# A change to a kernel

A Trainium2 kernel in Tile. Each change is traced through the code before it is run; then its result is given, and at the end why.

## The inputs

From the reference program:

~~~python
D_MODEL = 1024
BATCH = 1
SEQ = 1024
DEPTH = 1
HEAD_DIM = 64
N_ATTN_HEADS = 16
D_ATTN = N_ATTN_HEADS * HEAD_DIM
N_RWKV_HEADS = D_MODEL // HEAD_DIM
D_RWKV = N_RWKV_HEADS * HEAD_DIM
ROPE_DIM = HEAD_DIM // 4
ROPE_THETA = 500000.0
DILATED_GROUPS = ((128, 1), (512, 4), (2048, 16))
BLOCK = 128
DECAY_LORA = 64
ICLR_LORA = 64
GATE_LORA = 128
D_FF = -(-8 * D_MODEL // (3 * 256)) * 256
RMS_EPS = 1e-6
GN_EPS = 64e-5
N_BRANCHES = 2
D_SHIFTED = 3 * D_RWKV + DECAY_LORA + ICLR_LORA + GATE_LORA
D_IN_PROJ = 3 * D_ATTN + D_SHIFTED + N_BRANCHES * D_MODEL
kernel_name = "hybrid_dilated_attn_rwkv7_block"
_drawn_inputs = setup_inputs
def setup_inputs(seed: int = 0) -> dict:
    key = jax.random.key(seed)
    ks = jax.random.split(key, 22)
    f32 = jnp.float32
    L = DEPTH
    def nrm(k, shape, scale):
        return jax.random.normal(k, shape, f32) * scale
    return {
        "x": nrm(ks[0], (BATCH, SEQ, D_MODEL), 1.0),
        "norm_mix_g": 1.0 + nrm(ks[1], (L, D_MODEL), 0.02),
        "w_in": nrm(ks[2], (L, D_MODEL, D_IN_PROJ), D_MODEL ** -0.5),
        "shift_mu": jax.random.uniform(ks[3], (L, D_SHIFTED), f32),
        "decay_w0": jax.random.uniform(ks[4], (L, D_RWKV), f32, -6.0, 1.0),
        "decay_w2": nrm(ks[5], (L, DECAY_LORA, D_RWKV), 0.1 * DECAY_LORA ** -0.5),
        "iclr_a0": nrm(ks[6], (L, D_RWKV), 0.1),
        "iclr_a2": nrm(ks[7], (L, ICLR_LORA, D_RWKV), 0.1 * ICLR_LORA ** -0.5),
        "gate_g2": nrm(ks[8], (L, GATE_LORA, D_RWKV), GATE_LORA ** -0.5),
        "k_k": 0.85 + nrm(ks[9], (L, D_RWKV), 0.02),
        "k_a": 1.0 + nrm(ks[10], (L, D_RWKV), 0.02),
        "r_k": nrm(ks[11], (L, N_RWKV_HEADS, HEAD_DIM), 0.1),
        "ln_x_w": 1.0 + nrm(ks[12], (L, D_RWKV), 0.02),
        "ln_x_b": nrm(ks[13], (L, D_RWKV), 0.02),
        "proj_attn": nrm(ks[14], (L, D_ATTN, D_MODEL), D_ATTN ** -0.5),
        "proj_rwkv": nrm(ks[15], (L, D_RWKV, D_MODEL), D_RWKV ** -0.5),
        "w_out": nrm(ks[16], (L, D_MODEL, D_MODEL), D_MODEL ** -0.5),
        "norm_ffn_g": 1.0 + nrm(ks[17], (L, D_MODEL), 0.02),
        "ffn_w_gate": nrm(ks[18], (L, D_MODEL, D_FF), D_MODEL ** -0.5),
        "ffn_w_up": nrm(ks[19], (L, D_MODEL, D_FF), D_MODEL ** -0.5),
        "ffn_w_down": nrm(ks[20], (L, D_FF, D_MODEL), D_FF ** -0.5),
        "norm_final_g": 1.0 + nrm(ks[21], (D_MODEL,), 0.02),
    }
def setup_inputs(seed=0):
    import zlib
    import numpy as np
    out = dict(_drawn_inputs(seed))
    spreads = {}
    factors = {'norm_mix_g': 4.18,
     'decay_w2': 64.0,
     'iclr_a0': 4.132,
     'iclr_a2': 4.331,
     'k_k': 200.0,
     'k_a': 8.0,
     'ln_x_w': 200.0,
     'ln_x_b': 200.0,
     'norm_ffn_g': 31.512,
     'norm_final_g': 20.729}
    for name, (base, spread) in spreads.items():
        noise = np.random.default_rng([zlib.crc32(name.encode()), seed]).standard_normal(out[name].shape)
        drawn = base * np.exp(spread * noise) if base else spread * noise
        out[name] = __import__('jax').numpy.asarray(drawn.astype(out[name].dtype))
    for name, factor in factors.items():
        out[name] = (out[name] * factor).astype(out[name].dtype)
    return out
~~~

## The kernel

This version passes the check below. Parts that the changes do not touch are left out, as marked.

~~~python
from contextlib import ExitStack
import numpy as np
import concourse.bass as bass
import concourse.tile as tile
from concourse import mybir
from concourse.masks import make_identity
F32 = mybir.dt.float32
F32R = mybir.dt.float32r
BF16 = mybir.dt.bfloat16
AF = mybir.ActivationFunctionType
ALU = mybir.AluOpType
PSUM = bass.MemoryType.PSUM
P = 128
S = 1024
DM = 1024
KT = DM // P
NH = 16
HD = 64
NPAIR = NH // 2
HALF = 512
NF = 2816 // P
L = 64
NCH = HALF // L
NEG = -1.0e30
UNITS = ((0, 0), (1, 0), (0, 1), (1, 1))
LAG = 2
SOFT = 24 + 4 * LAG + 16
EG = 1.0
S0 = 0.3
# ... lines 30 to 36 stand in the diff
    half = 8
    inv = np.float32(500000.0) ** (-np.arange(half, dtype=np.float32) * np.float32(2.0 / 16))
    ang = np.arange(S, dtype=np.float32)[:, None] * inv.astype(np.float32)[None, :]
    cos, sin = np.cos(ang).astype(np.float32).T, np.sin(ang).astype(np.float32).T
    rc = np.ones((P, S), np.float32)
    rs = np.zeros((P, S), np.float32)
    for h in range(2):
        o = h * HD
        rc[o : o + 8] = cos
        rc[o + 8 : o + 16] = cos
        rs[o : o + 8] = -sin
        rs[o + 8 : o + 16] = sin
    d = 7 * P + np.arange(P)[:, None] - np.arange(S)[None, :]
# ... lines 50 to 70 left out
VECS = [
    ("norm_mix_g", 0, 8), ("shift_mu", 8, 26), ("decay_w0", 34, 8), ("iclr_a0", 42, 8),
    ("k_k", 50, 8), ("k_a", 58, 8), ("r_k", 66, 8), ("ln_x_w", 74, 8), ("ln_x_b", 82, 8),
# ... lines 74 to 77 left out
def chain_of(gens):
    for g in gens:
        yield from g
def mixed(*jobs):
    live = [[g, (e - s) / n, s + 0.5 * (e - s) / n] for g, n, s, e in jobs]
    while live:
# ... lines 84 to 90 left out
        yield j[0]
def run(*jobs, first_only=False):
    n = jobs[0][1]
    for g in mixed(*jobs):
        if g is jobs[0][0]:
            n -= 1
            if first_only and n == 0:
                return
class K:
    def __init__(self, ctx, tc, a):
# ... lines 101 to 104 left out
        self.dram = pool("dram", 1, space=bass.MemoryType.DRAM)
        self.hp = pool("h", 1)
        self.psg_ctx = ExitStack()
        self.psg = self.psg_ctx.enter_context(tc.tile_pool(name="psg", bufs=2, space=PSUM, reuse_waits="tile"))
    def setup(self, n0):
        nc, a = self.nc, self.a
        self.xt = [n0.tile([P, DM], F32, tag="xt", name=f"xt{i}", bufs=8) for i in range(8)]
        for i in range(4):
            nc.sync.dma_start(self.xt[i], a["x"][0, i * P : (i + 1) * P, :])
# ... lines 114 to 120 left out
        self.oka = self.const.tile([P, 8], F32, name="oka")
        nc.scalar.preload_act_table_set("sqrt_and_others")
        for names, eng in ((VECS[:1], nc.sync), (VECS[1:], nc.gpsimd)):
            rows = self.wp.tile([P, P], F32, tag="wraw", name=f"rows{len(names)}", bufs=3)
            nc.vector.memset(rows, 0.0)
            for n, o, c in names:
                src = a[n].rearrange("l (c p) -> (l c) p", p=P) if n != "r_k" else a[n].rearrange(
                    "l (c x) d -> (l c) (x d)", x=2)
                eng.dma_start(rows[o : o + c, :], src)
# ... lines 130 to 133 left out
        self.w_lora = self.weights(a["w_in"][0][:, C_LORA : C_LORA + P], "lora")
        for i in range(4, 8):
            nc.sync.dma_start(self.xt[i], a["x"][0, i * P : (i + 1) * P, :])
        mu = self.vec[:, 8:34]
        nc.vector.tensor_scalar(out=self.omu, in0=mu, scalar1=-1.0, scalar2=1.0, op0=ALU.mult, op1=ALU.add)
        ka = self.vec[:, V0["k_a"] : V0["k_a"] + 8]
        nc.vector.tensor_scalar(out=self.oka, in0=ka, scalar1=-1.0, scalar2=1.0, op0=ALU.mult, op1=ALU.add)
    def v(self, name, i):
        o = V0[name] + i
        return self.vec[:, o : o + 1]
    def rstd(self, pool, src, name):
        nc = self.nc
        junk = pool.tile([P, DM], F32, tag="nj", name=f"nj_{name}", bufs=1)
        st = pool.tile([P, 2], F32, tag="nst", name=f"nst_{name}", bufs=4)
        nc.scalar.activation(junk, src, AF.Square, accum_out=st[:, 0:1])
        nc.scalar.activation(st[:, 0:1], st[:, 0:1], AF.Sqrt, bias=self.eps[:, 0:1], scale=1.0 / DM)
# ... lines 150 to 153 left out
    def to_features(self, xs, dst, half, gname, psum):
        nc = self.nc
        hi, lo = dst
        for f in range(KT):
            pt = psum.tile([P, HALF], F32, tag="tr", name=f"trf_{gname}_{half}_{f}")
            for j in range(4):
                nc.tensor.transpose(pt[:, j * P : (j + 1) * P], xs[j][:, f * P : (f + 1) * P], self.ident)
# ... lines 161 to 164 left out
    def weights(self, src, name, lo_eng=None, pools=None):
        nc = self.nc
        src = src.rearrange("(k p) m -> p k m", p=P)
# ... lines 168 to 185 left out
    def gemm_steps(self, w, act, half, name, psum=None):
        nc = self.nc
        hi, lo = act[half]
        pg = (psum or self.psg).tile([P, HALF], F32, tag="g", name=f"pg_{name}_{half}")
# ... lines 190 to 198 left out
    def first_norm(self):
        nc, tc = self.nc, self.tc
        self.h = []
        with tc.tile_pool(name="n0", bufs=1) as pool, tc.tile_pool(name="n0p", bufs=3, space=PSUM) as ps:
            self.setup(pool)
            for half in range(2):
                xs = []
                for j in range(4):
                    i = half * 4 + j
                    xt = self.xt[i]
# ... lines 209 to 213 left out
    def attention(self, oa, fill, ob, pb):
        nc, tc, a = self.nc, self.tc, self.a
        with ExitStack() as ctx:
# ... lines 217 to 230 left out
            for pr in range(NPAIR):
                if pr + 1 < NPAIR:
                    ms = fill.get(pr, ())
# ... lines 234 to 239 left out
    def attn_gemm(self, pr):
        nc, sb, ps, h = self.nc, self.sb, self.ps, self.h
# ... lines 242 to 247 left out
                pt = ps.tile([P, HALF], F32, tag="pt", name=f"ptv{pr}_{u}", bufs=2)
# ... lines 249 to 256 left out
        for u in range(2):
            pg = yield from self.later(self.gemm_steps(w, h, u, f"v{pr}"), put)
# ... lines 259 to 263 left out
    def later(self, g, f):
# ... lines 265 to 272 left out
    def attn_qk(self, pr, kind, off):
        nc, sb, h, stk = self.nc, self.sb, self.h, self.stk
        w_in = self.a["w_in"][0]
        w = self.weights(w_in[:, off + pr * P : off + (pr + 1) * P], f"{kind}{pr}", nc.gpsimd)
        for u in range(2):
            nm = f"{kind}{pr}_{u}"
            cs = slice(u * HALF, (u + 1) * HALF)
            pg = yield from self.gemm_steps(w, h, u, nm)
# ... lines 281 to 292 left out
            for hh in range(2):
# ... lines 294 to 300 left out
                if kind == "q":
                    s2 = sb.tile([P, HALF], F32R, tag=f"sx{hh}", name=f"sx_{nm}_{hh}", bufs=3)
# ... lines 303 to 307 left out
    def attn_scores(self, pr, g, hh):
        nc, sb, ps, nbias, stk = self.nc, self.sb, self.ps, self.nbias, self.stk
        nm = f"{pr}_{g}_{hh}"
        probs = self.probs[pr, g, hh] = []
        for j in range(4):
# ... lines 313 to 319 left out
            for b in range(g + 1):
                n = min(HALF, nk - b * HALF)
                sc = ps.tile([P, HALF], F32, tag="sc", name=f"sc{nm}_{j}_{b}", bufs=3)
                kk = stk[pr, "k", hh, b][:, :n]
# ... lines 324 to 326 left out
                nc.vector.tensor_tensor_reduce(
                    out=pb[:, b * HALF : b * HALF + n], in0=sc[:, :n], in1=nbias[:, bo : bo + n],
                    scale=1.0, scalar=(3.0e38 if last is None else last), op0=ALU.add, op1=ALU.min,
# ... lines 330 to 339 left out
    def attn_values(self, pr, g, hh, oa):
        nc, sb, ps = self.nc, self.sb, self.ps
        nm = f"{pr}_{g}_{hh}"
        probs, vt = self.probs[pr, g, hh], self.vt[pr]
        if hh == 0:
            self.ob[g] = sb.tile([P, HALF], F32, tag="ob", name=f"ob{pr}_{g}", bufs=2)
        ob = self.ob[g]
# ... lines 347 to 349 left out
        for kb in range(nkb + LAG):
            if kb < nkb:
                j0 = max(0, kb - 4 * g)
                c0 = j0 * P
                pt = ps.tile([P, HALF], F32, tag="pt", name=f"pt{nm}_{kb}", bufs=2)
# ... lines 355 to 358 left out
                nc.scalar.copy(ph[:, c0:], pt[:, c0:])
# ... lines 360 to 366 left out
            yield
        A = hh * HD
        nc.scalar.copy(ob[A : A + HD], po[HD:P])
        nc.vector.tensor_tensor(out=ob[A : A + HD], in0=po[0:HD], in1=ob[A : A + HD], op=ALU.add)
        if hh == 1:
            nc.sync.dma_start(oa[pr * P : (pr + 1) * P, g * HALF : (g + 1) * HALF], ob)
    def attn_soft(self, pr, oa):
        for i, (g, hh) in enumerate(UNITS):
# ... lines 375 to 377 left out
            elif pr + 1 < NPAIR:
# ... lines 379 to 381 left out
            jobs = [(self.attn_values(pr, g, hh, oa), nv, 0.0, 1.0)]
            if nxt:
                jobs.append((nxt, 4, s0, e0))
            yield from mixed(*jobs)
    def shifted(self, sb, pg, i, u, prev, tag, nm, bufs):
        nc = self.nc
        tmp = self.wp.tile([P, HALF + 1], F32, tag="sh", name=f"sh_{nm}", bufs=2)
        if u == 0:
            nc.vector.memset(tmp[:, 0:1], 0.0)
        else:
            nc.vector.tensor_copy(tmp[:, 0:1], prev[:, HALF : HALF + 1])
        nc.scalar.activation(tmp[:, 1:], pg, AF.Copy, scale=self.v("shift_mu", i))
        xm = sb.tile([P, HALF], F32, tag=tag, name=f"xm_{nm}", bufs=bufs)
        nc.vector.scalar_tensor_tensor(out=xm, in0=pg, scalar=self.omu[:, i : i + 1], in1=tmp[:, 0:HALF],
                                       op0=ALU.mult, op1=ALU.add)
        return xm, tmp
    def lora(self, sd, ad, gd):
        nc, a, h, sb = self.nc, self.a, self.h, self.rb
        w_in = a["w_in"][0]
        R = (slice(0, HD), slice(HD, P))
        w2, g2 = (sb.tile([P, DM], F32, tag="uv", name=n, bufs=2) for n in ("w2", "g2"))
# ... lines 403 to 405 left out
        whh = sb.tile([P, 2, DM], F32R, tag="ab", name="whh", bufs=2)
        wll = sb.tile([P, DM], F32R, tag="bk", name="wll", bufs=1)
        ghi, glo = (sb.tile([P, DM], F32R, tag="bkt", name=n, bufs=2) for n in ("ghi", "glo"))
        for i, A in enumerate(R):
            for B in R:
                nc.scalar.copy(whh[B, i, :], w2[A])
            nc.vector.tensor_tensor(out=wll[A], in0=w2[A], in1=whh[A, i, :], op=ALU.subtract)
        nc.scalar.copy(ghi, g2)
        nc.vector.tensor_tensor(out=glo, in0=g2, in1=ghi, op=ALU.subtract)
        la, gl = [], []
        for dst, nm, c0, i, tag in ((la, "lora", C_LORA, 24, "rk"), (gl, "glo", C_GLO, 25, "tt")):
            w = self.w_lora if dst is la else self.weights(w_in[:, c0 : c0 + P], nm)
            prev = None
            for u in range(2):
                pg = yield from self.gemm_steps(w, h, u, nm)
                xm, prev = self.shifted(sb, pg, i, u, prev, tag, f"{nm}{u}", 2)
                x2 = sb.tile([P, 2, HALF], F32R, tag=("aab" if dst is la else "sv"), name=f"{nm}x{u}", bufs=2)
                if dst is la:
                    nc.scalar.activation(xm[R[0]], xm[R[0]], AF.Tanh)
                    for j, (A, B) in enumerate((R, R[::-1])):
                        nc.scalar.copy(x2[A, j, :], xm[A])
                        nc.vector.tensor_tensor(out=x2[B, j, :], in0=xm[A], in1=x2[A, j, :], op=ALU.subtract)
                else:
                    nc.scalar.activation(xm, xm, AF.Sigmoid)
                    nc.scalar.copy(x2[:, 0, :], xm)
                    nc.vector.tensor_tensor(out=x2[:, 1, :], in0=xm, in1=x2[:, 0, :], op=ALU.subtract)
                dst.append(x2)
                yield
        n = 0
        for pr in range(NPAIR):
            ms = slice(pr * P, (pr + 1) * P)
            for u in range(2):
                cs = slice(u * HALF, (u + 1) * HALF)
                x, y = la[u], gl[u]
                for kind, dst, bias, parts in (
                    ("w", sd, "decay_w0", ((whh[:, 0, ms], x[:, 0, :]), (wll[R[0], ms], x[R[0], 0, :]))),
                    ("a", ad, "iclr_a0", ((whh[:, 1, ms], x[:, 1, :]), (wll[R[1], ms], x[R[1], 1, :]))),
                    ("g", gd, None, ((ghi[:, ms], y[:, 0, :]), (ghi[:, ms], y[:, 1, :]), (glo[:, ms], y[:, 0, :]))),
                ):
                    pg = self.rp.tile([P, HALF], F32, tag=("pm", "lv", "pm", "st")[n % 4], name=f"pl{kind}{pr}_{u}",
                                      bufs=2 - n % 2)
                    for i, (lhs, rhs) in enumerate(parts):
                        nc.tensor.matmul(pg, lhs, rhs, start=(i == 0), stop=(i == len(parts) - 1))
                    t = sb.tile([P, HALF], F32, tag=("am", "gg", "sy", "sg")[n % 4], name=f"lt{kind}{pr}_{u}", bufs=1)
                    if bias:
                        self.last_sigmoid = nc.scalar.activation(t, pg, AF.Sigmoid, bias=self.v(bias, pr))
                    else:
                        nc.vector.tensor_copy(t, pg)
                    nc.sync.dma_start(dst[ms, cs], t)
                    n += 1
                yield
    def rwkv(self, sd, ad, gd, ob, first, fill):
        nc, tc, a = self.nc, self.tc, self.a
        with ExitStack() as ctx:
            pool = lambda n, b, **k: ctx.enter_context(tc.tile_pool(name=n, bufs=b, reuse_waits="tile", **k))
            self.rc, self.rb = pool("rc", 1), pool("rb", 1)
            self.rp = pool("rp", 1, space=PSUM)
            self.gmask = self.rc.tile([P, P], F32, name="gmask")
            self.bones = self.rc.tile([P, P], F32R, name="bones")
            self.cent = self.rc.tile([P, P], F32, name="cent")
            self.reset = self.rc.tile([P, HALF], BF16, name="reset")
            self.off16 = self.rc.tile([P, L], F32, name="off16")
            nc.sync.dma_start(self.gmask, a["c_gmask"])
            nc.sync.dma_start(self.cent, a["c_bones"])
            nc.gpsimd.dma_start(self.reset, a["c_reset"])
            nc.sync.dma_start(self.off16, a["c_off16"])
            nc.vector.tensor_copy(self.bones, self.cent)
            nc.vector.scalar_tensor_tensor(out=self.cent, in0=self.cent, scalar=-1.0 / HD, in1=self.ident,
                                           op0=ALU.mult, op1=ALU.add)
# ... lines 475 to 498 stand in the diff
                    jobs.append((self.rwkv_pre(n + 1), 11, 0.0, 1.0))
                if n + 2 < N:
                    jobs.append((self.rwkv_feat(n + 2, dd), 3, 0.4, 1.0))
                run(*jobs)
    def rwkv_gemm(self, pr, kinds):
        nc, a, sb = self.nc, self.a, self.rb
        h = self.h
        for kind in kinds:
            i0 = {"r": 0, "k": 8, "v": 16}[kind]
            c0 = C_SH + (i0 + pr) * P
            w = self.weights(a["w_in"][0][:, c0 : c0 + P], f"s{kind}{pr}", nc.gpsimd)
# ... lines 510 to 517 stand in the diff
        c0 = C_GA + m * P
        w = self.weights(self.a["w_in"][0][:, c0 : c0 + P], f"sg{m}", nc.gpsimd)
        for u in range(2):
            pg = yield from self.gemm_steps(w, self.h, u, f"sg{m}")
            t = self.wp.tile([P, HALF], F32, tag="sh", name=f"gt{m}_{u}", bufs=2)
            nc.scalar.copy(t, pg)
            nc.sync.dma_start(self.gates[m * P : (m + 1) * P, u * HALF : (u + 1) * HALF], t)
            yield
    def head_sums(self, src, nm):
        nc, sb = self.nc, self.rb
        hi = sb.tile([P, HALF], F32R, tag="hsh", name=f"hsh_{nm}", bufs=1)
        lo = sb.tile([P, HALF], F32R, tag="hsl", name=f"hsl_{nm}", bufs=1)
        nc.scalar.copy(hi, src)
        nc.vector.tensor_tensor(out=lo, in0=src, in1=hi, op=ALU.subtract)
        pss = self.rp.tile([P, HALF], F32, tag="st", name=f"pm{nm}", bufs=1)
        nc.tensor.matmul(pss, self.bones, hi, start=True, stop=False)
        nc.tensor.matmul(pss, self.bones, lo, start=False, stop=True)
        return pss
    def rsqrt(self, x, nm):
        nc, sb = self.nc, self.rb
        y = sb.tile([P, HALF], F32, tag="hsh", name=f"rq_{nm}", bufs=1)
        t = sb.tile([P, HALF], F32, tag="hsl", name=f"rt_{nm}", bufs=1)
        nc.scalar.activation(y, x, AF.Ln)
        nc.scalar.activation(y, y, AF.Exp, scale=-0.5)
# ... lines 542 to 564 stand in the diff
        A_.activation(pt[:, :, 1:], ch(sg), AF.Exp, scale=-DECAY)
# ... lines 566 to 582 stand in the diff
        yield
# ... lines 584 to 602 stand in the diff
            STT(out=ab[A, :, hh, 0, :], in0=ch(kk)[A], scalar=-1.0, in1=pt[A, :, 0:L], op0=ALU.mult, op1=ALU.mult)
            TT(out=ab[A, :, hh, 1, :], in0=ch(r)[A], in1=pt[A, :, 1:], op=ALU.mult)
            TT(out=bk[A, :, hh, :], in0=ch(at)[A], in1=ch(pi)[A], op=ALU.mult)
            TT(out=bk[A, :, 1 - hh, :], in0=ch(k)[A], in1=ch(pi)[A], op=ALU.mult)
        yield
        aab = f("aab", 2, [P, NCH, 2, L])
        for q in range(2):
            q4 = slice(4 * q, 4 * q + 4)
            gs = [pm(f"g{q}{hh}", [P, 4, P]) for hh in range(2)]
            for j in range(4):
                for hh, A, _ in heads:
                    T_.matmul(gs[hh][:, j, :], bk[A, 4 * q + j].rearrange("p i t -> p (i t)"),
                              ab[A, 4 * q + j, hh].rearrange("p i t -> p (i t)"), start=True, stop=True)
            m4 = self.gmask.unsqueeze(1).broadcast_to([P, 4, P])
            for hh, A, B in heads:
                TT(out=aab[A, q4].rearrange("p j i t -> p j (i t)"), in0=gs[hh][A], in1=m4[A], op=ALU.mult)
                dst = ab[B, q4, hh].rearrange("p j i t -> p j (i t)")
                A_.copy(dst, gs[hh][B])
                nc.gpsimd.tensor_tensor(out=dst, in0=dst, in1=m4[B], op=ALU.mult)
        yield
        d1 = self.dram.tile([NCH, 65 * P], F32, tag="d1", name=f"d1_{nm}", bufs=2)
        d2 = self.dram.tile([2, L, 16, 16], F32, tag="d2", name=f"d2_{nm}", bufs=2)
        for hh, A, _ in heads:
            o = hh * 65 * L
            nc.sync.dma_start(d1[:, o : o + L * L].rearrange("c (s t) -> s c t", t=L), aab[A, :, 0, :])
        a16 = f("a16", 1, [L, 16, 16])
        diag = bass.AP(tensor=d1.tensor, offset=d1.offset, ap=[[65 * 16, L], [L, 16], [1, 16]])
        nc.sync.dma_start(a16, diag)
# ... lines 631 to 641 stand in the diff
        for par, src in ((0, H0), (1, H1)):
            for hh, _, B in heads:
                A_.copy(sv[B, par::2, hh, :], pv[src, :, hh, :])
                A_.copy(uv[B, par::2, hh, :], pv[src, :, hh, :])
        bkt = f("bkt", 2, [P, NCH, P])
        for b in range(2):
            pk = pm(f"bk{b}", [P, 4, P])
            for x in range(4):
                T_.transpose(pk[:, x, :], bk[:, 4 * b + x].rearrange("p i t -> p (i t)"), self.ident)
# ... lines 651 to 657 stand in the diff
        tp, tm = f("t16", 1, [L, 2, 16, 16]), f("t16m", 1, [L, 16, 16])
        t16 = tp[:, 0]
        nc.gpsimd.memset(t16, 0.0)
        nc.gpsimd.memset(t16.rearrange("p i j -> p (i j)")[:, ::17], 1.0)
        for j in range(15):
            n_, m_ = 15 - j, j + 1
            TT(out=tm[:, :n_, :m_], in0=a16[:, j, j + 1 :].unsqueeze(2).broadcast_to([L, n_, m_]),
               in1=t16[:, j : j + 1, :m_].broadcast_to([L, n_, m_]), op=ALU.mult)
            TT(out=t16[:, j + 1 :, :m_], in0=t16[:, j + 1 :, :m_], in1=tm[:, :n_, :m_], op=ALU.add)
        V.tensor_copy(tp[:, 1], t16.rearrange("p i j -> p j i"))
        nc.sync.dma_start(d2.rearrange("t x i j -> x t (i j)"), tp.rearrange("x t i j -> x t (i j)"))
        td, tdt = f("td", 1, [P, NCH, 4, 16]), f("tdt", 1, [P, NCH, 4, 16])
        for i, (dst, eng) in enumerate(((td, nc.gpsimd), (tdt, nc.vector))):
            cmp_ = f(f"cmp{i}", 1, [P, NCH, 16])
            nc.sync.dma_start(cmp_, d2[i].rearrange("(c x) i j -> (x i) c j", c=NCH))
            eng.tensor_tensor(out=dst, in0=cmp_.unsqueeze(2).broadcast_to([P, NCH, 4, 16]),
                              in1=self.blk16.unsqueeze(1).unsqueeze(3).broadcast_to([P, NCH, 4, 16]), op=ALU.mult)
        td, tdt = (t.rearrange("p c b j -> p c (b j)") for t in (td, tdt))
        yield
        am = f("am", 1, [P, NCH, L])
        nc.gpsimd.tensor_tensor(out=am, in0=aab[:, :, 0, :],
                                in1=self.off16.unsqueeze(1).broadcast_to([P, NCH, L]), op=ALU.mult)
        wt = am
        tt = f("tt", 2, [P, NCH, L])
        pw = lv("w", [P, NCH, L])
        for c in range(NCH):
            for hh, A, _ in heads:
# ... lines 685 to 691 stand in the diff
            for hh in range(2):
                R = Q[2 * hh]
                T_.matmul(pw[R, c, :], tdt[R, c, 0:32], wt[R, c, 0:32], start=True, stop=True)
        for hh in range(2):
            R = Q[2 * hh]
            TT(out=ta[R], in0=pw[R], in1=td[R, :, 0:32], op=ALU.add)
        pw = lv("tt", [P, NCH, L])
        for c in range(NCH):
            for hh, A, _ in heads:
                T_.matmul(pw[A, c, :], wt[A, c, :], tdt[A, c, :], start=True, stop=True)
        TT(out=tt, in0=pw, in1=tdt, op=ALU.add)
        yield
        w2 = f("w2", 1, [P, NCH, 32])
        pw = lv("w2", [P, NCH, 32])
        for c in range(NCH):
            for hh in range(2):
                R, R1 = Q[2 * hh], Q[2 * hh + 1]
                T_.matmul(pw[R1, c, :], aab[R, c, 0, 32:64], ta[R, c, :], start=True, stop=True)
        for hh in range(2):
            A_.copy(w2[Q[2 * hh + 1]], pw[Q[2 * hh + 1]])
        pw = lv("t2", [P, NCH, 32])
        for c in range(NCH):
            for hh in range(2):
                R, R1 = Q[2 * hh], Q[2 * hh + 1]
                T_.matmul(pw[R, c, :], w2[R1, c, :], tt[R1, c, 32:64], start=True, stop=True)
        for hh in range(2):
            A_.copy(tt[Q[2 * hh], :, 32:64], pw[Q[2 * hh]])
        self.unit[n] = dict(ab=ab, aab=aab, tt=tt, sv=sv, uv=uv, bkt=bkt, rk=rk, pt=pt)
# ... lines 720 to 767 stand in the diff
        pvr = self.head_sums(sq, f"var_{nm}")
# ... lines 769 to 778 stand in the diff
        for u, (hi, lo) in enumerate(halves):
            for k in range(KT):
                pool, tag, b = bufs[n % len(bufs)]
                n += 1
                raw = pool.tile([P, HALF], F32, tag=tag, name=f"or{src.tensor.name}{u}_{k}", bufs=b)
                nc.sync.dma_start(raw, src[k * P : (k + 1) * P, u * HALF : (u + 1) * HALF])
                nc.scalar.copy(hi[:, k, :], raw)
                nc.vector.tensor_tensor(out=lo[:, k, :], in0=raw, in1=hi[:, k, :], op=ALU.subtract)
                if k % 2:
                    yield
    def proj_rwkv(self, ob, pb):
        nc = self.nc
        act = [self.act("ob", u) for u in range(2)]
        yield from self.load_act(ob, act, ((self.wp, "wraw", 3), (self.sb, "rt", 2)))
        for m in range(KT):
            ms = slice(m * P, (m + 1) * P)
            w = self.weights(self.a["proj_rwkv"][0][:, ms], f"pb{m}")
            for u in range(2):
                pg = yield from self.gemm_steps(w, act, u, f"pb{m}")
                t = self.wp.tile([P, HALF], F32, tag="sh", name=f"pbt{m}_{u}", bufs=2)
                nc.vector.tensor_copy(t, pg)
                nc.sync.dma_start(pb[ms, u * HALF : (u + 1) * HALF], t)
                yield
    def merge(self, x1, oa, pb, rest):
        nc, tc, a = self.nc, self.tc, self.a
        NQ = 4
        W = DM // NQ
        wq = []
        def w_quarter(pool, q):
            hi, lo = (pool.tile([P, KT, W], F32R, tag=x, name=f"wo{x}{q}") for x in ("woh", "wol"))
            for k in range(0, KT, 2):
                raw = self.wp.tile([P, 2, W], F32, tag="wraw", name=f"wor{q}_{k}", bufs=3)
                src = a["w_out"][0][k * P : (k + 2) * P, q * W : (q + 1) * W]
                nc.sync.dma_start(raw, src.rearrange("(k p) m -> p k m", p=P))
                nc.scalar.copy(hi[:, k : k + 2, :], raw)
# ... lines 814 to 818 left out
        with pool("woa", 1) as wa, pool("mgq", 2, space=PSUM) as ps:
            with pool("mg", 2) as sb, pool("oa", 1) as op:
                oact = [[op.tile([P, KT, HALF], F32R, name=f"oa{x}{u}") for x in ("hi", "lo")] for u in range(2)]
                for _ in chain_of([self.load_act(oa, oact, [(sb, x, 2) for x in ("sga", "sgb")]), rest]):
# ... lines 823 to 826 left out
                for m in range(KT):
                    ms = slice(m * P, (m + 1) * P)
# ... lines 829 to 833 left out
                    for u in range(2):
                        cs = slice(u * HALF, (u + 1) * HALF)
                        sa, sg = (sb.tile([P, HALF], F32, tag=x, name=f"{x}{m}_{u}") for x in ("sga", "sgb"))
                        t = self.wp.tile([P, HALF], F32, tag="sh", name=f"pbl{m}_{u}", bufs=2)
                        nc.sync.dma_start(t, pb[ms, cs])
                        nc.sync.dma_start(sg, self.gates[DM + m * P : DM + (m + 1) * P, cs])
                        nc.sync.dma_start(sa, self.gates[ms, cs])
                        nc.scalar.activation(sg, sg, AF.Sigmoid)
                        nc.scalar.activation(sa, sa, AF.Sigmoid)
                        nc.gpsimd.tensor_tensor(out=t, in0=t, in1=sg, op=ALU.mult)
                        pg = self.gemm(w, oact, u, f"pa{m}")
                        nc.vector.tensor_tensor(out=sa, in0=pg, in1=sa, op=ALU.mult)
                        nc.vector.tensor_tensor(out=sa, in0=sa, in1=t, op=ALU.add)
                        hi, lo = macts[u]
                        nc.scalar.copy(hi[:, m, :], sa)
                        nc.vector.tensor_tensor(out=lo[:, m, :], in0=sa, in1=hi[:, m, :], op=ALU.subtract)
            with pool("wob", NQ - 1) as wb:
                for q in range(1, NQ):
                    w_quarter(wb, q)
                for q, (whi, wlo) in enumerate(wq):
                    for i in range(8):
                        mhi, mlo = macts[i // 4]
                        ts_ = slice(i % 4 * P, (i % 4 + 1) * P)
                        pt = ps.tile([P, W], F32, tag="wo", name=f"wo{q}_{i}", bufs=3)
# ... lines 858 to 862 left out
                        dst = x1[:, i, q * W : (q + 1) * W]
                        nc.vector.tensor_tensor(out=dst, in0=pt, in1=dst, op=ALU.add)
    def second_norm(self, rp, x1):
        tc, nc = self.tc, self.nc
        acts, raws = [], {}
        with tc.tile_pool(name="n2", bufs=1, side="right", reuse_waits="tile") as pool, \
                tc.tile_pool(name="n2p", bufs=3, space=PSUM, reuse_waits="tile") as ps:
            for half in range(2):
                xs = []
                for j in range(4):
                    i = half * 4 + j
                    r = self.rstd(pool, x1[:, i, :], f"y{i}")
                    xt = pool.tile([P, DM], F32, tag="xt", name=f"yt{i}", bufs=5)
                    nc.vector.tensor_scalar(out=xt, in0=x1[:, i, :], scalar1=r, scalar2=None, op0=ALU.mult)
                    nc.gpsimd.dma_start(self.x1d[i * P : (i + 1) * P, :], x1[:, i, :])
                    xs.append(xt)
                hi, lo = self.act("h2", half)
                acts.append((hi, lo))
                for f in range(KT):
                    pt = ps.tile([P, HALF], F32, tag="tr", name=f"trf_norm_ffn_g_{half}_{f}")
                    for j in range(4):
                        nc.tensor.transpose(pt[:, j * P : (j + 1) * P], xs[j][:, f * P : (f + 1) * P], self.ident)
                    g = self.v("norm_ffn_g", f)
                    raw = rp[half][:, f % rp[half].shape[1], :]
                    if half == 0 or f < KT // 2:
                        nc.vector.tensor_scalar(out=raw, in0=pt, scalar1=g, scalar2=None, op0=ALU.mult)
                        nc.scalar.activation(hi[:, f, :], pt, AF.Copy, scale=g)
                        nc.vector.tensor_tensor(out=lo[:, f, :], in0=raw, in1=hi[:, f, :], op=ALU.subtract)
                        raws[half, f] = raw
                    else:
                        nc.scalar.activation(hi[:, f, :], pt, AF.Copy, scale=g)
                        nc.vector.scalar_tensor_tensor(out=lo[:, f, :], in0=pt, scalar=g, in1=hi[:, f, :],
                                                       op0=ALU.mult, op1=ALU.subtract)
        return acts, raws
    def second_sums(self, xp, sp4, s3, acts, raws, ss):
# ... lines 898 to 903 left out
        for k in range(H):
            a11, a12, a21 = raws[0, k], raws[0, k + H], raws[1, k]
            s1, s2 = ss[:, k % 2 * 2, :], ss[:, k % 2 * 2 + 1, :]
# ... lines 907 to 915 left out
    def split(self, src, hi, lo, eng=None):
# ... lines 917 to 919 left out
    def ffn(self, xp, x1, out):
        nc, tc, a = self.nc, self.tc, self.a
        V, T_ = nc.vector, nc.tensor
# ... lines 923 to 928 left out
        PRODS = (("A11", "B11", 0), ("S2", "T2", 1), ("A12", "B21", 0), ("S3", "T3", 1), ("S1", "T1", 0),
                 ("A22", "T4", 1), ("S4", "B22", 0))
        TI = {"T1": 0, "T3": 1, "T4": 2, "T2": 3}
        wdn = a["ffn_w_down"][0]
        def down_raw(p, j, home):
# ... lines 934 to 937 left out
            if wn in TI:
                src = td[j][TI[wn]]
            else:
                r0, c0 = 2 * j + (wn[1] == "2"), int(wn[2] == "2")
                src = wdn[r0 * P : (r0 + 1) * P, c0 * HALF : (c0 + 1) * HALF]
# ... lines 943 to 945 left out
        with ExitStack() as ctx:
# ... lines 947 to 955 left out
            ps = ctx.enter_context(pool("ffq", 6, space=PSUM))
            ft = lambda tag, nm, bufs: sb.tile([P, HALF], F32, tag=tag, name=nm, bufs=bufs)
            def finish(j, f):
                s1, s2, s3, s4 = (ft("fs", f"fs{x}_{j}", 4) for x in "1234")
# ... lines 960 to 967 left out
            def down_sums(j):
                w = sw.tile([P, 2, 2, HALF], F32, tag="wr", name=f"wd{j}", bufs=4)
                src = a["ffn_w_down"][0][2 * j * P : (2 * j + 2) * P, :]
# ... lines 971 to 978 left out
            def load(j):
                r = {}
                for kind, name in (("g", "ffn_w_gate"), ("u", "ffn_w_up")):
                    t = r[kind] = sw.tile([P, KT, 2, P], F32, tag="wr", name=f"w{kind}{j}", bufs=4)
                    src = a[name][0][:, 2 * j * P : (2 * j + 2) * P]
# ... lines 984 to 988 left out
            for x in range(2):
# ... lines 990 to 992 left out
                for u in range(2):
                    t = f[f"A{u + 1}{x + 1}"] = ft("gf", f"gf0_{x}_{u}", 6)
                    pg = self.gemm(wg, acts, u, f"fg{x}")
                    nc.scalar.activation(t, pg, AF.Silu)
                    pu = self.gemm(wu, acts, u, f"fu{x}")
# ... lines 998 to 1014 left out
            ORDER = (("A11", "B11", "a"), ("S2", "T2", "b"), ("A12", "B21", "a"), ("S3", "T3", "c"), ("S1", "T1", "d"),
# ... lines 1016 to 1019 left out
            def prep(j, p, kind):
# ... lines 1021 to 1042 left out
                src = {"B11": b11, "B21": b21, "B22": b22, "T1": t1, "T2": t2, "T3": b12, "T4": t2}[ORDER[p][1]]
# ... lines 1044 to 1047 left out
            def products(j, p, kind):
# ... lines 1049 to 1051 left out
                first = p in (0, 1, 3, 4)
# ... lines 1053 to 1056 left out
                for k in range(H):
                    for lw, rx in ((whi, ahi), (whi, alo), (wlo, ahi)):
                        T_.matmul(pm, lw[:, k, :], rx[:, k, :], start=(first and n == 0), stop=(n == 3 * H - 1),
                                  skip_group_check=True)
                        n += 1
                return pm
            def evacuate(j, p, kind, pm):
# ... lines 1064 to 1083 left out
                else:
                    dst, add, name = {4: ("u3", "u3", "A22"), 5: ("c21", "u2", "A21"), 6: ("u2", "u2", "A12")}[p]
# ... lines 1086 to 1103 left out
        with ExitStack() as ctx:
            up = ctx.enter_context(pool("fu", 1))
            sb = ctx.enter_context(pool("fw", 1))
            ps = ctx.enter_context(pool("fo", 8, space=PSUM))
# ... lines 1108 to 1168 left out
            for s in range(-LEAD, len(seq)):
# ... lines 1170 to 1180 left out
                b, first = PRODS[p][2], p in (0, 1, 3, 4)
# ... lines 1182 to 1194 left out
def block(ctx, tc, a, out):
    k = K(ctx, tc, a)
    d = {n: k.dram.tile([DM, S], F32, name=n) for n in ("oa", "ob", "pb", "sd", "ad", "gd")}
    k.gates = k.dram.tile([2 * DM, S], F32, name="gates")
# ... lines 1199 to 1227 left out
~~~

## The check

Each version is built for the chip and then run in the instruction-level simulator with its race detector on. The run must end, and the outputs must be finite and agree with the reference within bounds. A version can fail by a data race, a semaphore race, a deadlock, NaN or inf, wrong values, a read of memory that it has not written, or a refusal by the build. The simulator fills memory that was never written with NaN and refuses most reads of bytes that still belong to an earlier tile. Tile gives a tile its slot at its first write; tiles of one tag take their slots in the order in which the code first writes them, while other ready work may be reordered; a deadlock over slots is found when the kernel is built.

## Change 1, to the kernel above

~~~diff
--- before.py
+++ after.py
@@ -30,7 +30,7 @@
 S1 = 0.7
 SE = 0.6
 PB = (4, 4)
-GATES = ((0, 1, 2), {1: (3,), 3: (4,), 5: (5,), 7: (6,), 9: (7,), 11: (8,), 13: (9,), 14: (10, 11), 15: (12, 13, 14)}, {7: (15,)})
+GATES = ((), {2: (0,), 4: (1,), 6: (2,), 8: (3,), 10: (4, 5), 11: (6, 7), 12: (8, 9), 13: (10, 11), 14: (12, 13), 15: (14,)}, {7: (15,)})
 DECAY = float(np.exp(np.float64(-0.5)))
 C_K, C_V, C_SH, C_LORA, C_GLO, C_GA, C_GB = 1024, 2048, 3072, 6144, 6272, 6400, 7424
 def host_constants():
@@ -475,24 +475,26 @@
             self.blk16 = self.rc.tile([P, 4], F32, name="blk16")
             nc.sync.dma_start(self.blk16, a["c_blk16"])
             self.xm, self.svs, self.unit, self.feat = {}, {}, {}, {}
+            self.xd = {x: self.dram.tile([DM, S], F32, name=f"xd{x}") for x in "rkv"}
             dd = (sd, ad)
             N = 2 * NPAIR
             gates = lambda ms: [self.gate_gemm(m) for m in ms]
-            run((chain_of([self.lora(sd, ad, gd), self.rwkv_gemm(0, "krv")]), 1, 0.0, 1.0))
+            run((chain_of([self.lora(sd, ad, gd), self.rwkv_gemm(0, "k"), self.rwkv_gemm(1, "k")]), 1, 0.0, 1.0))
             with tc.issue_after(self.last_sigmoid.ins):
                 pre = nc.scalar.preload_act_table_set("natural_log_exp_and_others")
             with tc.issue_after(pre.ins):
-                run((chain_of([self.rwkv_feat(0, dd), self.rwkv_pre(0)]), 14, 0.0, 1.0), (self.rwkv_feat(1, dd), 3, 0.5, 1.0),
-                    (chain_of(gates(first)), 9 * len(first), 0.0, 1.0))
+                run((self.rwkv_feat(0, dd, "k"), 3, 0.1, 0.5), (self.rwkv_pre(0), 11, 0.6, 1.0), (self.rwkv_feat(1, dd), 3, 0.7, 1.0),
+                    (chain_of([self.rwkv_gemm(0, "rv"), self.rwkv_gemm(1, "rv")]), 36, 0.0, 0.6),
+                    (chain_of(gates(first)), 9 * len(first) + 1, 0.6, 1.0))
+            later = [(q, x) for q in range(2, NPAIR) for x in "krv"]
             for n in range(N):
-                pr, u = n // 2, n % 2
                 ms = fill.get(n, ())
-                f = gates(ms)
-                nf = 9 * len(ms)
-                if pr + 1 < NPAIR:
-                    f.insert(0, self.rwkv_gemm(pr + 1, "v" if u else "kr"))
-                    nf += 9 if u else 18
-                jobs = [(self.rwkv_chain(n, gd, ob), 26, 0.0, 1.0)]
+                k = 3 if n < 2 else 1 + n % 2
+                f = [self.rwkv_gemm(*x) for x in later[:k]]
+                later = later[k:]
+                f += gates(ms)
+                nf = 9 * len(f)
+                jobs = [(self.rwkv_chain(n, gd, ob), 15, 0.0, 1.0)]
                 if f:
                     jobs.append((chain_of(f), nf, 0.0, 1.0 if nf > 9 else 0.6))
                 if n + 1 < N:
@@ -510,8 +512,8 @@
             prev = None
             for u in range(2):
                 pg = yield from self.gemm_steps(w, h, u, f"s{kind}{pr}")
-                self.xm[kind, pr, u], prev = self.shifted(sb, pg, i0 + pr, u, prev, f"xm{kind}", f"{kind}{pr}_{u}",
-                                                          3 if kind == "k" else 2)
+                xm, prev = self.shifted(sb, pg, i0 + pr, u, prev, "xs", f"{kind}{pr}_{u}", 1)
+                nc.sync.dma_start(self.xd[kind][pr * P : (pr + 1) * P, u * HALF : (u + 1) * HALF], xm)
                 yield
     def gate_gemm(self, m):
         nc = self.nc
@@ -542,23 +544,35 @@
         nc.scalar.activation(t, y, AF.Square)
         nc.vector.scalar_tensor_tensor(out=t, in0=x, scalar=-0.5, in1=t, op0=ALU.mult, op1=ALU.mult)
         nc.vector.scalar_tensor_tensor(out=x, in0=t, scalar=1.5, in1=y, op0=ALU.add, op1=ALU.mult)
-    def rwkv_feat(self, n, dd):
+    def block_of(self, d, n):
+        pp, qd = n // 4, n % 4
+        W = HALF // 2
+        return d[2 * pp * P : (2 * pp + 2) * P, qd * W : (qd + 1) * W].rearrange("(x p) t -> p x t", x=2)
+    def loaded(self, n, kinds):
+        for x in kinds:
+            t = self.xm[x, n] = self.rb.tile([P, HALF], F32, tag=f"xm{x}", name=f"xm{x}_{n}", bufs=2)
+            self.nc.sync.dma_start(t.rearrange("p (x t) -> p x t", x=2), self.block_of(self.xd[x], n))
+    def rwkv_feat(self, n, dd, kinds="krv"):
         nc, sb, ps = self.nc, self.rb, self.rp
         V, A_, T_ = nc.vector, nc.scalar, nc.tensor
-        pr, u = n // 2, n % 2
-        nm = f"{pr}_{u}"
-        ms, cs = slice(pr * P, (pr + 1) * P), slice(u * HALF, (u + 1) * HALF)
+        pp, qd = n // 4, n % 4
+        nm = f"{pp}_{qd}"
+        src = lambda d: self.block_of(d, n)
         f = lambda tag, bufs=1, shape=None: sb.tile(shape or [P, HALF], F32, tag=tag, name=f"{tag}_{nm}", bufs=bufs)
         pm = lambda n, shape=None: ps.tile(shape or [P, HALF], F32, tag="pm", name=f"pm{n}_{nm}", bufs=2)
         H0, H1 = slice(0, L), slice(L, P)
         heads = ((0, H0, H1), (1, H1, H0))
-        col = lambda n: self.v(n, pr)
+        col = lambda n, x: self.v(n, 2 * pp + x)
         ch = lambda t: t.rearrange("p (c t) -> p c t", t=L)
         TT, STT, TS = V.tensor_tensor, V.scalar_tensor_tensor, V.tensor_scalar
         sd, ad = dd
         sg, at = f("sg"), f("at", 2)
-        nc.sync.dma_start(sg, sd[ms, cs])
-        nc.sync.dma_start(at, ad[ms, cs])
+        xs = (slice(0, HALF // 2), slice(HALF // 2, HALF))
+        halves = lambda t: t.rearrange("p (x t) -> p x t", x=2)
+        nc.sync.dma_start(halves(sg), src(sd))
+        nc.sync.dma_start(halves(at), src(ad))
+        self.loaded(n, kinds)
+        k = self.xm["k", n]
         V.tensor_tensor_scan(sg, self.reset, sg, 0.0, op0=ALU.mult, op1=ALU.add)
         pt = f("pt", 3, [P, NCH, L + 1])
         V.memset(pt[:, :, 0:1], 1.0)
@@ -566,17 +580,20 @@
         pi = f("pi", 2)
         A_.activation(pi, sg, AF.Exp, scale=DECAY)
         yield
-        k = self.xm["k", pr, u]
         sq = f("sq")
-        A_.activation(sq, k, AF.Square, scale=col("k_k"))
+        for x, c in enumerate(xs):
+            A_.activation(sq[:, c], k[:, c], AF.Square, scale=col("k_k", x))
         pss = self.head_sums(sq, f"ss_{nm}")
         TS(out=sq, in0=pss, scalar1=1e-24, scalar2=None, op0=ALU.max)
         yield
         self.rsqrt(sq, f"ss_{nm}")
         kk = f("kk", 2)
-        STT(out=kk, in0=k, scalar=col("k_k"), in1=sq, op0=ALU.mult, op1=ALU.mult)
+        for x, c in enumerate(xs):
+            STT(out=kk[:, c], in0=k[:, c], scalar=col("k_k", x), in1=sq[:, c], op0=ALU.mult, op1=ALU.mult)
         ka = sq
-        A_.activation(ka, at, AF.Identity, scale=col("k_a"), bias=self.oka[:, pr : pr + 1])
+        for x, c in enumerate(xs):
+            A_.activation(ka[:, c], at[:, c], AF.Identity, scale=col("k_a", x),
+                          bias=self.oka[:, 2 * pp + x : 2 * pp + x + 1])
         TT(out=k, in0=k, in1=ka, op=ALU.mult)
         TT(out=at, in0=at, in1=kk, op=ALU.mult)
         self.feat[n] = (pt, pi, kk, at)
@@ -584,19 +601,20 @@
     def rwkv_pre(self, n):
         nc, sb, ps = self.nc, self.rb, self.rp
         V, A_, T_ = nc.vector, nc.scalar, nc.tensor
-        pr, u = n // 2, n % 2
-        nm = f"{pr}_{u}"
-        ms, cs = slice(pr * P, (pr + 1) * P), slice(u * HALF, (u + 1) * HALF)
+        pp, qd = n // 4, n % 4
+        nm = f"{pp}_{qd}"
+        src = lambda d: self.block_of(d, n)
         f = lambda tag, bufs=1, shape=None: sb.tile(shape or [P, HALF], F32, tag=tag, name=f"{tag}_{nm}", bufs=bufs)
         pm = lambda n, shape=None: ps.tile(shape or [P, HALF], F32, tag="pm", name=f"pm{n}_{nm}", bufs=2)
         H0, H1 = slice(0, L), slice(L, P)
         heads = ((0, H0, H1), (1, H1, H0))
-        col = lambda n: self.v(n, pr)
+        col = lambda n, x: self.v(n, 2 * pp + x)
         ch = lambda t: t.rearrange("p (c t) -> p c t", t=L)
         TT, STT, TS = V.tensor_tensor, V.scalar_tensor_tensor, V.tensor_scalar
         lv = lambda n, shape: ps.tile(shape, F32, tag="lv", name=f"lv{n}_{nm}", bufs=1)
-        r, k = (self.xm[x, pr, u] for x in "rk")
         pt, pi, kk, at = self.feat[n]
+        self.loaded(n, [x for x in "rv" if (x, n) not in self.xm])
+        r, k, v = (self.xm[x, n] for x in "rkv")
         ab = f("ab", 2, [P, NCH, 2, 2, L])
         bk = f("bk", 1, [P, NCH, 2, L])
         for hh, A, _ in heads:
@@ -631,11 +649,10 @@
         yield
         sv = sb.tile([P, NCH, 2, L], F32, tag="sv", name=f"sv_{nm}", bufs=2)
         self.svs[n] = sv
-        if u == 0:
-            nc.gpsimd.memset(sv[0:L, 0, 0, :], 0.0)
-            nc.gpsimd.memset(sv[L:P, 0, 1, :], 0.0)
+        if qd == 0:
+            nc.gpsimd.memset(sv[0:L, 0::4, 0, :], 0.0)
+            nc.gpsimd.memset(sv[L:P, 0::4, 1, :], 0.0)
         uv = f("uv", 2, [P, NCH, 2, L])
-        v = self.xm["v", pr, u]
         pv = pm("vt", [P, 4, 2, L])
         for q in range(4):
             T_.matmul(pv[:, q].rearrange("p h d -> p (h d)"), v[:, q * P : (q + 1) * P], self.cent, start=True, stop=True)
@@ -651,7 +668,9 @@
             A_.copy(bkt[:, 4 * b : 4 * b + 4, :], pk)
         yield
         rk = f("rk", 2)
-        STT(out=rk, in0=r, scalar=col("r_k"), in1=k, op0=ALU.mult, op1=ALU.mult)
+        for x in range(2):
+            c = slice(x * HALF // 2, (x + 1) * HALF // 2)
+            STT(out=rk[:, c], in0=r[:, c], scalar=col("r_k", x), in1=k[:, c], op0=ALU.mult, op1=ALU.mult)
         pb = self.head_sums(rk, f"bonus_{nm}")
         TT(out=rk, in0=pb, in1=v, op=ALU.mult)
         yield
@@ -685,7 +704,7 @@
                 T_.matmul(pw[A, c, :], am[A, c, :], td[A, c, :], start=True, stop=True)
         A_.copy(wt, pw)
         yield
-        ta = f("ta", 1, [P, NCH, 32])
+        ta = f("a16", 1, [P, NCH, 32])
         Q = [slice(32 * i, 32 * i + 32) for i in range(4)]
         pw = lv("ta", [P, NCH, 32])
         for c in range(NCH):
@@ -720,48 +739,61 @@
     def rwkv_chain(self, n, gd, ob):
         nc, sb, ps = self.nc, self.rb, self.rp
         V, A_, T_ = nc.vector, nc.scalar, nc.tensor
-        pr, u = n // 2, n % 2
-        nm = f"{pr}_{u}"
-        ms, cs = slice(pr * P, (pr + 1) * P), slice(u * HALF, (u + 1) * HALF)
+        pp, qd = n // 4, n % 4
+        nm = f"{pp}_{qd}"
+        src = lambda d: self.block_of(d, n)
         f = lambda tag, bufs=1, shape=None: sb.tile(shape or [P, HALF], F32, tag=tag, name=f"{tag}_{nm}", bufs=bufs)
         pm = lambda n, shape=None: ps.tile(shape or [P, HALF], F32, tag="pm", name=f"pm{n}_{nm}", bufs=2)
         H0, H1 = slice(0, L), slice(L, P)
         heads = ((0, H0, H1), (1, H1, H0))
-        col = lambda n: self.v(n, pr)
+        col = lambda n, x: self.v(n, 2 * pp + x)
         TT, STT, TS = V.tensor_tensor, V.scalar_tensor_tensor, V.tensor_scalar
         ab, aab, tt, sv, uv, bkt, rk, pt = (self.unit[n][x] for x in "ab aab tt sv uv bkt rk pt".split())
         gt = f("gg")
-        nc.sync.dma_start(gt, gd[ms, cs])
+        nc.sync.dma_start(gt.rearrange("p (x t) -> p x t", x=2), src(gd))
         py = ps.tile([P, HALF], F32, tag="py", name=f"py_{nm}", bufs=1)
-        cp = lambda n: ps.tile([P, HALF], F32, tag="ch", name=f"ch{n}_{nm}", bufs=1)
-        for c in range(NCH):
+        cp = lambda n: ps.tile([P, 2, L], F32, tag="ch", name=f"ch{n}_{nm}", bufs=1)
+        NC = NCH // 2
+        for c in range(NC):
+            both = [(x, x * NC + c) for x in range(2)]
             px = cp(f"x{c}")
-            for hh, A, _ in heads:
-                T_.matmul(px[A, 0:L], ab[:, c, hh, 0, :], sv[:, c, hh, :], start=True, stop=True)
-            xt = f("xt", 2, [P, L])
-            A_.copy(xt, px[:, 0:L])
+            for x, cx in both:
+                for hh, A, _ in heads:
+                    T_.matmul(px[A, x, :], ab[:, cx, hh, 0, :], sv[:, cx, hh, :], start=True, stop=True)
+            xt = f("xt", 1, [P, 2, L])
+            A_.copy(xt, px)
             yield
             pu = cp(f"u{c}")
-            for hh, A, _ in heads:
-                T_.matmul(pu[A, 0:L], tt[A, c, :], xt[A], start=True, stop=True)
-            V.tensor_copy(uv[H0, c, 0, :], pu[H0, 0:L])
-            A_.copy(uv[H1, c, 1, :], pu[H1, 0:L])
+            for x, cx in both:
+                for hh, A, _ in heads:
+                    T_.matmul(pu[A, x, :], tt[A, cx, :], xt[A, x, :], start=True, stop=True)
+            V.tensor_copy(uv[H0, c::NC, 0, :], pu[H0])
+            A_.copy(uv[H1, c::NC, 1, :], pu[H1])
             yield
-            if not (u == 1 and c == NCH - 1):
-                nsv, ncx = (sv, c + 1) if c < NCH - 1 else (self.svs[n + 1], 0)
-                s2 = f("s2", 1, [P, L])
+            if not (qd == 3 and c == NC - 1):
+                s2 = f("s2", 1, [P, 2, L])
                 for hh, A, _ in heads:
-                    A_.activation(s2[A], sv[A, c, hh, :], AF.Copy, scale=pt[A, c, L : L + 1])
+                    nc.gpsimd.tensor_tensor(out=s2[A], in0=sv[A, c::NC, hh, :],
+                                            in1=pt[A, c::NC, L : L + 1].broadcast_to([L, 2, L]), op=ALU.mult)
                 pd = cp(f"d{c}")
+                for x, cx in both:
+                    for hh, A, _ in heads:
+                        T_.matmul(pd[A, x, :], bkt[:, cx, A], uv[:, cx, hh, :], start=True, stop=True)
+                for x, cx in both:
+                    nsv, ncx = (sv, cx + 1) if c < NC - 1 else (self.svs[n + 1], x * NC)
+                    for hh, A, _ in heads:
+                        STT(out=nsv[A, ncx, hh, :], in0=pd[A, x, :], scalar=pt[A, cx, L : L + 1], in1=s2[A, x, :],
+                            op0=ALU.mult, op1=ALU.add)
+                yield
+        for part in range(2):
+            for c in range(NCH):
                 for hh, A, _ in heads:
-                    T_.matmul(pd[A, 0:L], bkt[:, c, A], uv[:, c, hh, :], start=True, stop=True)
-                for hh, A, _ in heads:
-                    STT(out=nsv[A, ncx, hh, :], in0=pd[A, 0:L], scalar=pt[A, c, L : L + 1], in1=s2[A],
-                        op0=ALU.mult, op1=ALU.add)
-            for hh, A, _ in heads:
-                y = py[A, c * L : c * L + L]
-                T_.matmul(y, sv[:, c, hh, :], ab[:, c, hh, 1, :], start=True, stop=False)
-                T_.matmul(y, uv[A, c, hh, :], aab[A, c, 1, :], start=False, stop=True)
+                    y = py[A, c * L : c * L + L]
+                    if part == 0:
+                        T_.matmul(y, sv[:, c, hh, :], ab[:, c, hh, 1, :], start=(c == 0), stop=False, skip_group_check=True)
+                    else:
+                        T_.matmul(y, uv[A, c, hh, :], aab[A, c, 1, :], start=False, stop=(c == NCH - 1),
+                                  skip_group_check=True)
             yield
         sq = f("sy")
         A_.activation(sq, py, AF.Square)
@@ -769,10 +801,12 @@
         A_.activation(sq, pvr, AF.Identity, scale=1.0 / HD, bias=self.eps[:, 1:2])
         self.rsqrt(sq, f"var_{nm}")
         TT(out=sq, in0=py, in1=sq, op=ALU.mult)
-        A_.activation(sq, sq, AF.Identity, scale=col("ln_x_w"), bias=col("ln_x_b"))
+        for x in range(2):
+            c = slice(x * HALF // 2, (x + 1) * HALF // 2)
+            A_.activation(sq[:, c], sq[:, c], AF.Identity, scale=col("ln_x_w", x), bias=col("ln_x_b", x))
         TT(out=sq, in0=sq, in1=rk, op=ALU.add)
         TT(out=sq, in0=sq, in1=gt, op=ALU.mult)
-        nc.sync.dma_start(ob[ms, cs], sq)
+        nc.sync.dma_start(src(ob), sq.rearrange("p (x t) -> p x t", x=2))
     def load_act(self, src, halves, bufs):
         nc = self.nc
         n = 0
~~~

### Trace

1. The diff, in order.
 - `GATES`: gate gemms 0 to 8 move to later units, 9 to 13 one unit earlier.
 - `rwkv`: new DRAM tiles `xdr`, `xdk`, `xdv`; a new prologue; a `later` list; chain weight 26 becomes 15.
 - `rwkv_gemm`: writes an `xs` tile (bufs 1) and stores it to `xd`.
 - `block_of`, `loaded`: DRAM blocks of two pairs by 256 tokens; tags `xmr`, `xmk`, `xmv`, bufs 2.
 - `rwkv_feat`, `rwkv_pre`: per-half scalars; `sv` memset at `0::4`; `ta` moves to tag `a16`.
 - `rwkv_chain`: 4 steps over both pairs; `ch` tiles [P, 2, L]; `s2` on GpSimd; the `py` matmuls go last, as one group per head.
 - Tail: per-half `ln_x` and a block store to `ob`.

2. Coverage of the gates. The new dictionary holds 0; 1; 2; 3; 4,5; 6,7; 8,9; 10,11; 12,13; 14, and the third part holds 15, so all 16 occur once. `first` is empty, so its job is an empty chain with n = 1: no division by zero. It is exhausted at its first step, an ending that `mixed` must handle for every generator anyway (those lines are left out).

3. Coverage of the gemms. `later` has 6·3 = 18 entries. n=0 takes (2,k),(2,r),(2,v); n=1 takes (3,k),(3,r),(3,v); n=2 takes (4,k); n=3 takes (4,r),(4,v); n=4 takes (5,k); n=5 takes (5,r),(5,v); n=6 to 9 take pairs 6 and 7. `rwkv_feat(4)` is emitted at n=2 and needs pairs 2 and 3: ready after n=1. `rwkv_feat(8)` at n=6 needs 4 and 5: ready after n=5. `rwkv_feat(12)` at n=10 needs 6 and 7: ready after n=9. `run` drains all jobs before the next n, so every store precedes its load in the code.

4. Does the prologue load `r` or `v` before they are stored? Feat 0 takes only "k", and `rwkv_gemm(0, "k")` and `(1, "k")` finish in the earlier `run`. The "rv" chain has weight 36 over 0 to 0.6, one step each 0.0167. `rwkv_pre(0)` first steps at 0.6 + 0.2/11 = 0.618 and loads unit 0, columns 0:256, which only u=0 stores. With 9 steps per kind, the last u=0 store falls near step 32, position 0.53. `gemm_steps` is partly left out; were it 10 steps per kind, the u=0 store is step 35, at 0.575, and the u=1 store step 40, at 0.658. `rwkv_feat(1)` starts at 0.75 and reads columns 256:512, again u=0. The order holds in both counts. Feat 0 takes its third step at 0.1 + 2.5·0.133 = 0.433, so `self.feat[0]` exists before 0.618.

5. Shapes of a block. `block_of` gives [128, 2, 256] from 256 rows; the SBUF side keeps partitions in dim 0. Chunk `cx = x*4 + c` lies at columns x·256 + c·64. The reset scan, `d1`/`d2` and inversion steps work chunk by chunk, so the new order of chunks does not matter to them. The token shift needs sequence neighbours, and it is done in `shifted` before the store.

6. Slots. `xmk`: feat(n+2) fills while pre(n+1) reads; unit n's pre ended in the earlier `run`; two slots suffice. `xs`, one slot: written, stored, released before the next write. `pt` has 3 slots for chain n, pre n+1, feat n+2. Does sharing tag `a16` clash? `a16` [L,16,16] is 1024 bytes and `ta` [P,8,32] is 1024 bytes. The last read of `a16` is in the 15-step loop, before `ta` is first written; `ta` is read for `w2`, and the next unit's `a16` follows it. No use crosses. Name reuse is harmless: the passing code gave `xt_{nm}` to eight tiles.

7. Space. `xmk` loses 2048 bytes, `ta` 1024; `xs` adds 2048, `s2` 256; `xt` stays 512 in total. That shrinks by 768 bytes. PSUM tags and counts stay; a `ch` tile still takes one bank.

8. State carry. At qd=0, `sv[0:L, 0::4, 0, :]` clears chunks 0 and 4, the starts of both pairs. Trip c=0: px from cx 0 and 4; `uv[H0, 0::4, 0, :]` has shape [64, 2, 64] as `pu[H0]` has; `nsv` writes cx+1 = 1 and 5. Trip c=3, qd<3: `nsv` is `svs[n+1]`, indices 0 and 4. Is that tile created? The chain reaches this at its 12th call, position 11.5/15 = 0.767; pre(n+1) creates `sv` at its fourth call, 3.5/11 = 0.318. At qd=3, c=3 the carry is skipped, and the next unit memsets instead.

9. GpSimd operands. `s2[A]`, `sv[A, c::NC, hh, :]` and the broadcast `pt[A, c::NC, L:L+1]` are all SBUF with shape [64, 2, 64], starting on the same partition; no PSUM touches GpSimd. The STT that follows computes pd·pt + sv·pt, the old formula.

10. The `py` bank. Part 0, c=0 has `start=(c == 0)` for each head; c=1 to 7 have start false; part 1 accumulates. Could the start wipe or miss anything? The Trainium skill's PSUM page states that `first_mm` clears the bits of the whole 2 KiB bank on the quadrants written. Head 0 writes quadrants 0 and 1, head 1 quadrants 2 and 3, so neither clears the other's. Chunks 1 to 7 of part 0 then find clear bits and overwrite; part 1 finds set bits and adds. Both starts come before any other write there, and matmuls complete in program order per the TensorE page. Chunk 0's operands are ready no later than the other chunks'. `skip_group_check=True` on each covers the open group.

11. The `ch` bank. Each px, pu, pd slice is one matmul with start and stop true; a later start clears bits, not finished data. The two heads' row tiles write different quadrants.

12. Tail. `ln_x_w` and `ln_x_b` take 2pp+x per half, as do `k_k`, `k_a`, `oka`, `r_k`. No leftover `pr`, `u`, `ms` or `cs` is visible in the three functions. In `rwkv_pre` the lambda `src` is overwritten by `for par, src`, but is never called there. The store to `ob` uses the same block map over all 16 units: 4 row groups by 4 quarters cover [1024, 1024].

13. Weighing: no fault was found. The riskiest new access is the group of non-starting matmuls into `py`, closed by the chunk-0 `start=(c == 0)` whose clear spans the whole bank of that head's quadrants. Second is the prologue's load of `r` and `v`, closed by the 0.6 boundary. The forecast is a pass.

Verdict before the run: it passes the check (chance of passing: 84 in 100).

### Result

The version passed the check. It also gave the right result on a Trainium2 chip.

## Why change 1 passed

A near version produced NaN or inf:

~~~text
NonfiniteError: xdr_332 has 32768 nan elements, 50%
~~~

From that version to this one:

~~~diff
--- before.py
+++ after.py
@@ -31,5 +31,5 @@
 SE = 0.6
 PB = (4, 4)
-GATES = ((), {0: (0,), 2: (1,), 4: (2,), 6: (3,), 8: (4,), 10: (5,), 12: (6, 7), 13: (8, 9), 14: (10, 11), 15: (12, 13, 14)}, {7: (15,)})
+GATES = ((), {2: (0,), 4: (1,), 6: (2,), 8: (3,), 10: (4, 5), 11: (6, 7), 12: (8, 9), 13: (10, 11), 14: (12, 13), 15: (14,)}, {7: (15,)})
 DECAY = float(np.exp(np.float64(-0.5)))
 C_K, C_V, C_SH, C_LORA, C_GLO, C_GA, C_GB = 1024, 2048, 3072, 6144, 6272, 6400, 7424
@@ -490,5 +490,5 @@
             for n in range(N):
                 ms = fill.get(n, ())
-                k = 1 + n % 2
+                k = 3 if n < 2 else 1 + n % 2
                 f = [self.rwkv_gemm(*x) for x in later[:k]]
                 later = later[k:]
~~~

The order of `later` could break most easily. A block in `loaded` spans two pairs, and `rwkv_feat(4)`, emitted at n=2, loads `r` rows of pairs 2 and 3. `k = 3 if n < 2 else 1 + n % 2` takes three entries at n=0 and three at n=1, so (3,"r") is stored in an earlier `run`.

With `k = 1 + n % 2` the near version takes (2,k); (2,r),(2,v); (3,k). Then (3,r) and (3,v) are issued only at n=3, and `rwkv_feat(4)`, emitted at n=2, finds no pair 3 rows of `xdr`. The load is 128·512 = 65536 elements, and pair 3 is half, 32768: exactly the message's "32768 nan elements, 50%" in `xdr_332`. The unit is likely 4, the first to meet this; the message names no unit. `k` escaped there, since (3,k) is taken at n=2 and `rwkv_feat(4)` starts late, at 0.4 + 0.1 = 0.5.

The rule comes from the code and the message: a read issued before its write takes unwritten DRAM, which the simulator fills with NaN. The `GATES` hunk does not reorder the loads.

The trace in hindsight. The forecast was right. Step 3 decided it: it lists six entries taken by n=1 and matches pairs 2 and 3 to unit 4 at n=2. Step 13 ranked `py` and the prologue first and did not name the `later` schedule as the riskiest place, though step 3 had closed it. Step 4 rests on the left-out `gemm_steps` yields, tested at 9 and 10 steps per kind. Step 2 relies on left-out lines of `mixed`. The pass settles the empty gate chain and the prologue order for this build; the chip result was right too.

To carry over. When a block read begins to span two producers' rows in DRAM, list for each unit the loop trip that issues its load and the trip that issues the last store of every row, for each tensor separately.
